# A change to a kernel

A Trainium2 kernel in raw Bass. Each change is traced through the code before it is run; then its result is given, and at the end why.

## The inputs

From the reference program:

~~~python
D_MODEL = 1024
BATCH = 1
SEQ = 128
DEPTH = 2
DEC_BATCH = 1
DEC_SEQ = 256
PAST_LEN = 128
GRID_W = 64
N_MIXERS = 2
N_ATTN_LAYERS = (DEPTH + 1) // 2
N_FOURIER_LAYERS = DEPTH // 2
N_HEADS = 8
HEAD_DIM = 64
V_DIM = 2 * HEAD_DIM
Q_WIDTH = N_HEADS * 2 * HEAD_DIM
K_WIDTH = N_HEADS * 2 * HEAD_DIM
V_WIDTH = N_HEADS * V_DIM
QKV_WIDTH = Q_WIDTH + K_WIDTH + V_WIDTH
ROPE_BASE = 10000.0
Q_BLOCK = 128
N_FOURIER_GROUPS = 8
FOURIER_GROUP_DIM = D_MODEL // N_FOURIER_GROUPS
N_EXPERT_GROUPS = 4
EXPERTS_PER_GROUP = 8
N_EXPERTS = N_EXPERT_GROUPS * EXPERTS_PER_GROUP
D_EXPERT = 256
TOP_K_IN_GROUP = 2
N_MOD = 6
LN_EPS = 1e-5
DEEPNORM_ALPHA = (2.0 * DEPTH) ** 0.25
DEEPNORM_BETA = (8.0 * DEPTH) ** -0.25
kernel_name = "hybrid_diffattn_fnet_hmoe_diffusion_step"
_drawn_inputs = setup_inputs
def setup_inputs(seed: int = 0) -> dict:
    key = jax.random.key(seed)
    ks = jax.random.split(key, 24)
    f32 = jnp.float32
    d = D_MODEL
    def nrm(k, shape, scale):
        return jax.random.normal(k, shape, f32) * scale
    return {
        "x_prompt": nrm(ks[0], (BATCH, SEQ, d), 1.0),
        "x_sample": nrm(ks[1], (DEC_BATCH, DEC_SEQ, d), 1.0),
        "cache_k": nrm(ks[2], (DEC_BATCH, N_ATTN_LAYERS, PAST_LEN, N_HEADS, 2 * HEAD_DIM), 1.0),
        "cache_v": nrm(ks[3], (DEC_BATCH, N_ATTN_LAYERS, PAST_LEN, N_HEADS, V_DIM), 1.0),
        "c": nrm(ks[4], (DEC_BATCH, d), 1.0),
        "c_ctx": nrm(ks[5], (d,), 1.0),
        "w_ada": nrm(ks[6], (DEPTH, d, N_MOD * d), d ** -0.5),
        "b_ada": nrm(ks[7], (DEPTH, N_MOD * d), 0.02),
        "ln_gain": 1.0 + nrm(ks[8], (DEPTH, 2, d), 0.02),
        "ln_bias": nrm(ks[9], (DEPTH, 2, d), 0.02),
        "w_qkv": nrm(ks[10], (N_ATTN_LAYERS, d, QKV_WIDTH), d ** -0.5),
        "w_attn_out": nrm(ks[11], (N_ATTN_LAYERS, V_WIDTH, d), V_WIDTH ** -0.5 * DEEPNORM_BETA),
        "lambda_q1": nrm(ks[12], (N_ATTN_LAYERS, HEAD_DIM), 0.1),
        "lambda_k1": nrm(ks[13], (N_ATTN_LAYERS, HEAD_DIM), 0.1),
        "lambda_q2": nrm(ks[14], (N_ATTN_LAYERS, HEAD_DIM), 0.1),
        "lambda_k2": nrm(ks[15], (N_ATTN_LAYERS, HEAD_DIM), 0.1),
        "subln_gain": 1.0 + nrm(ks[16], (N_ATTN_LAYERS, V_DIM), 0.02),
        "w_fourier_out": nrm(ks[17], (N_FOURIER_LAYERS, d, d), d ** -0.5 * DEEPNORM_BETA),
        "w_router_group": nrm(ks[18], (DEPTH, d, N_EXPERT_GROUPS), d ** -0.5),
        "w_router_expert": nrm(ks[19], (DEPTH, d, N_EXPERTS), d ** -0.5),
        "w_expert_gate": nrm(ks[20], (DEPTH, N_EXPERTS, d, D_EXPERT), d ** -0.5),
        "w_expert_up": nrm(ks[21], (DEPTH, N_EXPERTS, d, D_EXPERT), d ** -0.5),
        "w_expert_down": nrm(ks[22], (DEPTH, N_EXPERTS, D_EXPERT, d), D_EXPERT ** -0.5 * DEEPNORM_BETA),
    }
def setup_inputs(seed=0):
    import zlib
    import numpy as np
    out = dict(_drawn_inputs(seed))
    spreads = {}
    factors = {'lambda_q1': 3.578, 'lambda_q2': 8.0, 'lambda_k2': 3.019, 'subln_gain': 5.857}
    for name, (base, spread) in spreads.items():
        noise = np.random.default_rng([zlib.crc32(name.encode()), seed]).standard_normal(out[name].shape)
        drawn = base * np.exp(spread * noise) if base else spread * noise
        out[name] = __import__('jax').numpy.asarray(drawn.astype(out[name].dtype))
    for name, factor in factors.items():
        out[name] = (out[name] * factor).astype(out[name].dtype)
    return out
~~~

## The kernel

This version passes the check below. Parts that the changes do not touch are left out, as marked.

~~~python
import math
from contextlib import ExitStack
import numpy as np
import concourse.bass as bass
from concourse import mybir
F32 = mybir.dt.float32
I32 = mybir.dt.int32
U32 = mybir.dt.uint32
ALU = mybir.AluOpType
ACT = mybir.ActivationFunctionType
AX = mybir.AxisListType.X
P = 128
D = 1024
KC = D // P
TILES = 3
TOK = TILES * P
HEADS = 8
HD = 64
NMOD = 6
GROUPS, PER_GROUP = 4, 8
EXPERTS = GROUPS * PER_GROUP
FE = 256
CAP = 64
PAIRS = EXPERTS // 2
PASSES = TOK // CAP
NLOG = GROUPS + EXPERTS
SLOTS = 4
# ... lines 28 to 33 left out
ADA_UNITS = NMOD * D // 512
# ... lines 35 to 38 left out
for _u in range(4):
    UNITS += [("qkv", 0, _u)] + _rest[3 * _u:3 * _u + 3]
UNITS += [("out", 0, 0), ("out", 0, 1)]
MOE_BASE = [len(UNITS)]
UNITS += [("expert", 0, e) for e in range(EXPERTS)]
UNITS += [("ada", 1, u) for u in range(4, ADA_UNITS)] + [("out", 1, 0), ("out", 1, 1)]
# ... lines 45 to 51 stand in the diff
    _sum[_n % SLOTS] += 16 * DMAS[_kind]
    LANDED.append(_sum[_n % SLOTS])
_C = {}
_at = 0
for _name, _w in (("ident", P), ("tri", P), ("ones", P), ("sel", 8 * P), ("cos", 2 * HD), ("sin", 2 * HD),
# ... lines 57 to 61 left out
def constants():
# ... lines 63 to 92 left out
    cp, sp = dft(P, 1.0 / P)
    cl, sl = dft(2 * P, (2 * P * P) ** -0.5)
    lat = np.stack([cl, -sl], 1).reshape(2, P, 2, 2 * P).transpose(1, 0, 2, 3)
    table = np.concatenate([cc, sc, cp, -sp, lat.reshape(P, -1)], 1)
    ids = np.arange(P)[:, None, None] + P * np.arange(TILES)[None, None, :] + TOK * np.arange(2)[None, :, None]
    empty = np.full((P, PASSES * PAIRS), INVALID)
    ints = np.concatenate([ids.reshape(P, -1), empty], 1)
    return {"k_rows": c.astype(np.float32), "k_dft": table.astype(np.float32), "k_ints": ints.astype(np.int32)}
class Memory:
    def __init__(self, nc, ctx):
        def sb(name, shape, dt=F32):
            return ctx.enter_context(nc.sbuf_tensor(name, shape, dt))
        self.ring = sb("ring", [P, SLOTS, SLOT])
# ... lines 106 to 109 left out
        self.rows = sb("k_rows_sb", [P, NCONST])
        self.ints = sb("k_ints_sb", [P, 6 + PASSES * PAIRS], I32)
        self.wr = sb("wr", [P, 2, KC, NLOG])
        self.cond = sb("cond", [2 * KC, P])
        self.silu = sb("silu", [P, KC, 32])
        self.col = sb("col", [P, 2, 2, 4, 2])
        self.lams = sb("lams", [P, 8])
        self.gain8 = sb("gain8", [P, P])
# ... lines 118 to 131 left out
        self.slot = sb("slot", [P, 6], I32)
        self.words_f = sb("words_f", [P, 2])
        self.words = sb("words", [P, 2], I32)
        self.table = sb("table", [P, 8 * PAIRS], I32)
        self.source = sb("source", [P, 8 * PAIRS], I32)
        self.gidx = sb("gidx", [P, 2], I32)
        self.sidx = sb("sidx", [P, 2], I32)
        K = 256
        self.arena = a = sb("arena", [P, 50 * K])
        def view(at, size):
            return a[:, int(at * K):int(at * K) + size]
        self.qkv = [view(9 * b, TILES * QK_W).rearrange("p (t n) -> p t n", t=TILES) for b in range(2)]
# ... lines 144 to 147 left out
        self.ctxk = view(25.5, D)
        self.ctxv = view(29.5, D)
        self.p = [[view(33.5 + 3 * b + 1.5 * j, TOK) for j in range(2)] for b in range(2)]
        self.pdT = [view(39.5 + 1.5 * b, TOK) for b in range(2)]
        self.lam = view(33.5, 4 * HD).rearrange("p (n d) -> p n d", n=4)
# ... lines 153 to 173 left out
        self.further = small(PAIRS)
# ... lines 175 to 179 left out
        self.gates = view(30, 2 * D).rearrange("p (i n) -> p i n", i=2)
        self.gb = view(38, 2 * D).rearrange("p (i n) -> p i n", i=2)
        self.G = [view(4 * b, D) for b in range(2)]
        self.GT = [view(8 + 4 * b, D).rearrange("p (c s) -> p c s", c=KC) for b in range(2)]
        self.sil = [view(16 + b, FE) for b in range(2)]
# ... lines 185 to 190 stand in the diff
        self.fT = self.h[:, :, :].rearrange("p t n -> p (t n)").rearrange("p (k n) -> p k n", k=KC)
    def const(self, name):
        return self.rows[:, _C[name][0]:_C[name][1]]
    def unit(self, n):
        return self.ring[:, n % SLOTS, :]
def bc(ap, shape):
    return ap.to_broadcast(shape)
def build(nc, A):
    ctx = ExitStack()
    with ctx:
        mem = Memory(nc, ctx)
        bank = mem.bank
        ident = mem.const("ident")
        sems = {}
        def sem(name):
            if name not in sems:
                sems[name] = ctx.enter_context(nc.semaphore(name))
            return sems[name]
# ... lines 209 to 218 stand in the diff
        norm_ready = sem("norm_ready")
        t8_ps, t8_act, t8_dve = sem("t8_ps"), sem("t8_act"), sem("t8_dve")
        qkv_ps, qkv_sb, rope_done = sem("qkv_ps"), sem("qkv_sb"), sem("rope_done")
        kv_stored = [sem(f"kv_stored{b}") for b in range(2)]
        qkT_ps, qT_sb, kT_sb = sem("qkT_ps"), sem("qT_sb"), sem("kT_sb")
        score_ps, nb_done, exp_done = sem("score_ps"), sem("nb_done"), sem("exp_done")
        pd_done, pdT_ps, pdT_sb, pv_ps, o_done = (sem(n) for n in ("pd_done", "pdT_ps", "pdT_sb", "pv_ps", "o_done"))
        lam_done, o_raw = sem("lam_done"), sem("o_raw")
        gate_ps, gate_sb = sem("gate_ps"), sem("gate_sb")
        proj_ps, proj_used = sem("proj_ps"), sem("proj_used")
        gb_in, gb_used = sem("gb_in"), sem("gb_used")
        rows_ps = sem("rows_ps")
        h_stored = [sem(f"h_stored{l}") for l in range(2)]
        logits_ps, route_in, route_out, pos_ps, msum_done = (
            sem(n) for n in ("logits_ps", "route_in", "route_out", "pos_ps", "msum_done"))
        slot_done, ids_out, table_in, source_done, words_done, mlp_end = (
            sem(n) for n in ("slot_done", "ids_out", "table_in", "source_done", "words_done", "mlp_end"))
        dft_in, chan_ps, chan_act, chan_dve = sem("dft_in"), sem("chan_ps"), sem("chan_act"), sem("chan_dve")
        four_ps, four_act, four_dve = sem("four_ps"), sem("four_act"), sem("four_dve")
        y_in = [sem(f"y_in{t}") for t in range(TILES)]
        x_done, out_done, lam_prod = sem("x_done"), sem("out_done"), sem("lam_prod")
# ... lines 240 to 248 stand in the diff
            eng.wait_ge(words_done, l + 1)
            with eng.Fori(0, 2) as half:
                word = eng.value_load(mem.words[0:1, bass.ds(half, 1)], min_val=0, max_val=(1 << 24) - 1)
                with eng.Fori(0, PAIRS // 4) as it:
                    for b in range(2):
                        n = half * (PAIRS // 2) + it * 2 + b
                        first(n, b, half * (PAIRS // 4) + it)
                        times = eng.snap((word >> (it * 6 + 3 * b)) & 7, min_val=0, max_val=PASSES - 1)
                        with eng.If(times > 0):
                            with eng.Fori(0, times) as r:
                                body(n, b, r + 1, eng.snap(further[eng]))
                                eng.reg_add(further[eng], further[eng], 1)
                        if start is not None:
                            start(n, b)
        further = {}
        block = ctx.enter_context(nc.Block())
        T8_LN = [0, 3]
        T8_O = 1
        T8_ROUTE = [2, 4]
        def wait_unit(eng, n):
            eng.wait_ge(landed[n % SLOTS], LANDED[n])
        ADA_ORDER = [n for n, unit in enumerate(UNITS) if unit[0] == "ada"]
        def wait_used(eng, n):
            kind, l, u = UNITS[n]
            if kind == "ada":
                eng.wait_ge(ada_ps, ADA_ORDER.index(n) + 1)
            elif kind == "qkv":
                eng.wait_ge(qkv_ps, 6 * u + 6)
# ... lines 277 to 283 stand in the diff
            eng.wait_ge(t8_act, 4 * (use + 1))
# ... lines 285 to 299 stand in the diff
                    wait_used(sp, n - SLOTS)
                dst, done = mem.unit(n), landed[n % SLOTS]
                if kind == "ada":
                    sp.dma_start(dst[:, 0:KC * 512].rearrange("p (k n) -> p k n", k=KC),
                                 A["w_ada"][l].rearrange("(k p) n -> p k n", p=P)[:, :, 512 * u:512 * u + 512]
                                 ).then_inc(done, 16)
                elif kind == "qkv":
                    w = A["w_qkv"][0].rearrange("(k p) n -> p k n", p=P)
                    for part in range(3):
                        sp.dma_start(dst.rearrange("p (k n) -> p k n", k=KC)[:, :, 256 * part:256 * part + 256],
                                     w[:, :, D * part + 256 * u:D * part + 256 * u + 256]).then_inc(done, 16)
                elif kind == "out":
                    w = A["w_attn_out"][0] if l == 0 else A["w_fourier_out"][0]
                    sp.dma_start(dst[:, 0:KC * 512].rearrange("p (k n) -> p k n", k=KC),
# ... lines 314 to 337 stand in the diff
        @block.gpsimd
        def _(pool):
            chain = [0]
            def link(ins):
                chain[0] += 1
                ins.then_inc(pool_chain, 1)
# ... lines 344 to 369 stand in the diff
            for u in range(4):
                buf = mem.qkv[u % 2]
# ... lines 372 to 392 left out
            def value(x):
                return x if isinstance(x, int) else pool.snap(x)
            further[pool] = pool.alloc_register("further")
            pool.reg_mov(further[pool], 0)
# ... lines 397 to 412 stand in the diff
                pool.indirect_dma_start(y_dram[l],
                                        bass.IndirectOffsetOnAxis(ap=mem.sidx[:, b:b + 1].bitcast(U32), axis=0),
                                        mem.O[b], None, bounds_check=out_bound, oob_is_err=False
                                        ).then_inc(S["scattered"], 16)
# ... lines 417 to 423 stand in the diff
                    pool.indirect_dma_start(t_dram[l],
                                            bass.IndirectOffsetOnAxis(ap=mem.slot[:, c:c + 1].bitcast(U32), axis=0),
                                            mem.ints[:, c:c + 1], None, bounds_check=table_bound,
                                            oob_is_err=False).then_inc(ids_out, 16)
                for b in range(2):
                    pool.memset(mem.G[b], 0.0).then_inc(g_clear, 1)
                pool.wait_ge(g_clear, 2 * (l + 1))
# ... lines 431 to 445 stand in the diff
            for b in range(2):
                pool.wait_ge(kv_stored[b], 64)
        @block.tensor
        def _(pe):
            count = {"ada": 0}
            def ada(n, to):
                wait_unit(pe, n)
                if count["ada"] >= 1:
                    pe.wait_ge(ada_done, count["ada"])
# ... lines 455 to 462 left out
            def columns(l):
                for u in range(4):
                    last = pe.transpose(bank[3][:, P * u:P * u + P], mem.m[:, l, u, :], ident)
                last.then_inc(col_ps, 1)
# ... lines 467 to 487 left out
            pe.wait_ge(cond_in, 32)
            pe.wait_ge(rows_in, 16)
            pe.transpose(bank[0][:, 0:2 * KC], mem.cond[:, :], mem.const("ident")[0:2 * KC, 0:2 * KC]).then_inc(cond_ps, 1)
# ... lines 491 to 497 stand in the diff
            pe.wait_ge(col_done, 1)
            t8(mem.h)
            def qkv_group(u, g):
                n = AT["qkv", 0, u]
                i = 6 * u + g
                t, half = (1, 2, 0)[g // 2], g % 2
# ... lines 504 to 512 left out
            def head_transposes(head):
# ... lines 514 to 517 left out
                pe.wait_ge(ada_done, count["ada"])
# ... lines 519 to 525 left out
                pe.transpose(bank[4][:, TOK:TOK + P], mem.ctxk[:, P * head:P * head + P], ident).then_inc(qkT_ps, 1)
# ... lines 527 to 557 left out
            wait_t8(pe, T8_LN[0])
            pe.wait_ge(ctx_in, 32)
# ... lines 560 to 576 left out
            pv(STEPS - 1)
            pe.wait_ge(o_done, STEPS)
            pe.wait_ge(ada_done, 16)
# ... lines 580 to 590 stand in the diff
                pe.wait_ge(S["gt_dve"], n + 1)
                for done, value in landings:
                    pe.wait_ge(done, value)
                for c in range(KC):
                    for e in range(2):
                        w = mem.ring[:, slots[e], 0:4 * D].rearrange("p (g k n) -> p g k n", g=2, k=KC)[:, :, c, :]
                        last = pe.matmul(bank[b][64 * e:64 * e + 64, :].rearrange("p (g n) -> p g n", g=2),
                                         mem.GT[b][:, c, 64 * e:64 * e + 64], w,
                                         start=(c == 0), stop=(c == KC - 1))
                last.then_inc(S["u_ps"], 1)
            def act_transposes(S, n, b):
                pe.wait_ge(S["act"], n + 1)
                for f in range(2):
# ... lines 604 to 611 stand in the diff
                    for f in range(2):
                        for e in range(2):
                            w = mem.ring[:, slots[e], 4 * D:].rearrange("p (k n) -> p k n", k=2)
                            last = pe.matmul(bank[5 + half][64 * e:64 * e + 64, :],
                                             mem.actT[b][:, f, 64 * e:64 * e + 64],
                                             w[:, f, 512 * half:512 * half + 512], start=(f == 0), stop=(f == 1))
                last.then_inc(S["d_ps"], 1)
            def mlp(l):
                S, base = main[l], MOE_BASE[l]
# ... lines 621 to 638 stand in the diff
                spread(l, 2, 0, (bank[6], bank[7])).then_inc(gate_ps, 1)
                project(l, srcT, 0)
                pe.wait_ge(gate_sb, 4 * l + 1)
                spread(l, 2, 1, (bank[6], bank[7])).then_inc(gate_ps, 1)
                project(l, srcT, 1)
            def expert_input(l):
                pe.wait_ge(proj_used, 6 * (l + 1))
                pe.wait_ge(gate_sb, 4 * l + 2)
                for i in range(2):
                    spread(l, 4, i, (bank[4 * i], bank[4 * i + 1]))
                    spread(l, 3, i, (bank[4 * i + 2], bank[4 * i + 3])).then_inc(rows_ps, 1)
# ... lines 650 to 655 stand in the diff
                                         mem.wr[:, l, k, :], start=(k == 0), stop=(k == KC - 1))
                last.then_inc(logits_ps, 1)
# ... lines 658 to 675 left out
            pe.wait_ge(norm_ready, 9)
            pe.wait_ge(col_done, 2)
            t8(mem.h)
            wait_t8(pe, T8_LN[1])
# ... lines 680 to 705 left out
            pe.wait_ge(four_act, KC // 2)
            pe.wait_ge(four_dve, KC // 2)
            pe.wait_ge(ada_done, 2 * ADA_UNITS)
# ... lines 709 to 712 left out
        def _(act):
            def t8_evict(use, l=None):
                for k in range(0, KC, 2):
                    act.wait_ge(t8_ps, KC * use + k + 1)
                    if l is None:
                        last = nc.scalar.copy(mem.hT[:, k, :], bank[k][:, 0:TOK])
                    else:
                        for i, (lo, hi) in enumerate(((0, P), (P, TOK))):
                            last = nc.scalar.activation(mem.hT[:, k, lo:hi], bank[k][:, lo:hi], ACT.Identity,
                                                        bias=mem.col[:, 0, k // 4, k % 4, i:i + 1],
                                                        scale=mem.col[:, 1, k // 4, k % 4, i:i + 1])
                    last.then_inc(t8_act, 1)
            def gate_evict(n, i, banks):
                act.wait_ge(gate_ps, n)
                nc.scalar.copy(mem.gates[:, i, :], mem.psum[:, 512 * banks:512 * banks + D]).then_inc(gate_sb, 1)
            def load_norm(idx):
                if idx >= 1:
# ... lines 730 to 743 stand in the diff
                    if u >= 1 and s % 3 == 0:
                        act.wait_ge(qkT_ps, g // 3 + 1)
# ... lines 746 to 753 left out
                    if u < 4:
                        i = 6 * u + s
                        t, half = (1, 2, 0)[s // 2], s % 2
# ... lines 757 to 763 left out
            def gt_evict(S, n, b):
                act.wait_ge(S["gt_ps"], n + 1)
                nc.scalar.copy(mem.GT[b][:, 0:4, :], bank[2].rearrange("p (c s) -> p c s", c=4)
                               ).then_inc(S["gt_act"], 1)
            def silu(S, n, b):
                act.wait_ge(S["u_ps"], n + 1)
                nc.scalar.activation(mem.sil[b], bank[b][:, 0:FE], ACT.Silu).then_inc(S["sil"], 1)
            def o_evict(S, n, b):
                act.wait_ge(S["d_ps"], n + 1)
                act.wait_ge(S["o_free"], n + 1)
                nc.scalar.copy(mem.O[b][:, 0:512], bank[5]).then_inc(S["o_act"], 1)
            further[act] = act.alloc_register("further")
            act.reg_mov(further[act], 0)
            act.sem_inc(extra["o_act"], 1)
            def expert_input(l):
                for t in range(TILES):
                    act.wait_ge(norm_ready, 6 * l + 4 + t)
                    act.dma_start(h_dram[l][P * t:P * t + P, :], mem.h[:, t, :]).then_inc(h_stored[l], 16)
# ... lines 782 to 790 left out
                act.dma_start(mem.table[:, 0:PASSES * PAIRS].rearrange("p (r n) -> p r n", r=PASSES),
                              t_dram[l].rearrange("(r p n) o -> p r (n o)", r=PASSES, p=P)).then_inc(table_in, 16)
            def mlp(l):
# ... lines 794 to 808 stand in the diff
                                  ).then_inc(y_in[t], 16)
                if l == 0:
                    act.dma_start(mem.dft, A["k_dft"]).then_inc(dft_in, 16)
# ... lines 812 to 816 left out
            act.wait_ge(col_done, 2)
# ... lines 818 to 837 left out
        def _(dve):
# ... lines 839 to 853 left out
            def normalise(src, dst, done=None):
                for t in range(TILES):
                    for i in range(2):
                        last = V.bn_stats(mem.stats[:, t, i, :], src[:, t, 512 * i:512 * i + 512])
                link(last)
                for t in range(TILES):
                    last = V.bn_aggr(mem.mv[:, t, :], mem.stats[:, t, :, :].rearrange("p i n -> p (i n)"))
                link(last)
                link(V.tensor_scalar(mem.rs_v[:, :], mem.mv[:, :, 1], EPS, None, ALU.add))
                inverse_sqrt(mem.rstd[:, :])
                for t in range(TILES):
                    last = V.tensor_scalar(dst[:, t, :], src[:, t, :], mem.mv[:, t, 0:1], mem.rstd[:, t:t + 1],
                                           ALU.subtract, ALU.mult)
                    if done is not None:
                        last.then_inc(done, 1)
                if done is None:
                    link(last)
            def ada_add(n):
                l, u = UNITS[n][1:]
                src = bank[7 if l == 1 and u >= 4 else 3][:, 0:P]
                ada_count[0] += 1
                dve.wait_ge(ada_ps, ada_count[0])
                V.tensor_tensor(mem.m[:, l, u, :], mem.m[:, l, u, :], src, ALU.add).then_inc(ada_done, 1)
            def columns(l):
                dve.wait_ge(col_ps, l + 1)
                link(V.tensor_copy(mem.col[:, :, :, :, :].rearrange("p s u j i -> p (s u j) i"),
                                   bank[3].rearrange("p (c r) -> p c r", r=32)[:, :, 0:2]))
                V.tensor_scalar(mem.col[:, 1], mem.col[:, 1], 1.0, None, ALU.add).then_inc(col_done, 1)
            def t8_evict(use, l=None):
                for k in range(1, KC, 2):
                    dve.wait_ge(t8_ps, KC * use + k + 1)
                    if l is None:
                        last = V.tensor_copy(mem.hT[:, k, :], bank[k][:, 0:TOK])
                    else:
                        for i, (lo, hi) in enumerate(((0, P), (P, TOK))):
                            last = V.tensor_scalar(mem.hT[:, k, lo:hi], bank[k][:, lo:hi],
# ... lines 890 to 896 stand in the diff
                                       accum_out=mem.lams[:, i:i + 1]).then_inc(lam_prod, 1)
                dve.wait_ge(lam_prod, i + 1)
            link(V.tensor_scalar(mem.gain8[:, :], mem.gain8[:, :], 1.0 - LAM_INIT, None, ALU.mult))
            dve.wait_ge(lam_done, 1)
# ... lines 901 to 914 stand in the diff
                for j in range(2):
                    last = V.reduce_max(mem.mx[:, g % 2, j:j + 1], bank[5 + j][:, 0:w], AX)
# ... lines 917 to 967 left out
            def post_norm(idx, done=None):
# ... lines 969 to 973 left out
                for t in range(TILES):
                    last = V.tensor_tensor(mem.x[:, t, :], mem.x[:, t, :], mem.gb[:, 1, :], ALU.add)
                    if done is not None:
                        last.then_inc(done, 1)
# ... lines 978 to 980 left out
            def mixer_output(l):
                for half in range(2):
                    for t in range(TILES):
                        i = 0 if t == 0 else 1
                        dve.wait_ge(gate_sb, 4 * l + 1 + i)
                        dve.wait_ge(proj_ps, 6 * l + 3 * half + t + 1)
                        V.tensor_tensor(mem.tmp[:, t, 512 * half:512 * half + 512], bank[3 * half + t],
                                        mem.gates[:, i, 512 * half:512 * half + 512], ALU.mult).then_inc(proj_used, 1)
# ... lines 989 to 1000 left out
            def route(l):
# ... lines 1002 to 1037 left out
                base = bc(mem.const("slotbase").unsqueeze(1), [P, TILES, EXPERTS])
# ... lines 1039 to 1046 left out
                V.tensor_copy(mem.words[:, :], mem.words_f[:, :]).then_inc(words_done, 1)
# ... lines 1048 to 1059 left out
                V.tensor_copy(mem.slot[:, :], mem.r6[:, 4]).then_inc(slot_done, 1)
# ... lines 1061 to 1064 left out
                V.tensor_copy(mem.source[:, 0:PASSES * PAIRS], mem.table_g).then_inc(source_done, 1)
            def expert_input(l):
                normalise(mem.x, mem.h)
                for t in range(TILES):
# ... lines 1069 to 1072 left out
                    V.tensor_tensor(mem.h[:, t, :], mem.h[:, t, :], mem.psum[:, 2048 * i + D:2048 * i + 2 * D], ALU.add
                                    ).then_inc(norm_ready, 1)
                t8_evict(T8_ROUTE[l])
                route(l)
            def gt_evict(S, n, b):
                dve.wait_ge(S["gt_ps"], n + 1)
                V.tensor_copy(mem.GT[b][:, 4:8, :], bank[3].rearrange("p (c s) -> p c s", c=4)
                              ).then_inc(S["gt_dve"], 1)
            def up_times(S, n, b):
                dve.wait_ge(S["sil"], n + 1)
                V.tensor_tensor(mem.act[b], mem.sil[b], bank[b][:, FE:2 * FE], ALU.mult).then_inc(S["act"], 1)
            def at_evict(S, n, b):
                dve.wait_ge(S["at_ps"], n + 1)
                V.tensor_copy(mem.actT[b], bank[4][:, 0:2 * P].rearrange("p (f s) -> p f s", f=2)
                              ).then_inc(S["at_sb"], 1)
            def o_evict(S, n, b):
                dve.wait_ge(S["d_ps"], n + 1)
                dve.wait_ge(S["o_free"], n + 1)
                V.tensor_copy(mem.O[b][:, 512:D], bank[6]).then_inc(S["o_dve"], 1)
            further[dve] = dve.alloc_register("further")
            dve.reg_mov(further[dve], 0)
            dve.sem_inc(extra["o_dve"], 1)
# ... lines 1095 to 1106 stand in the diff
                    dve.wait_ge(y_in[t], 16 * (l + 1))
                    y0, y1 = mem.Y[:, t, 0, :], mem.Y[:, t, 1, :]
                    link(V.tensor_scalar(y0, y0, mem.w[:, 0, t:t + 1], None, ALU.mult))
# ... lines 1110 to 1123 left out
            dve.wait_ge(col_done, 2)
# ... lines 1125 to 1159 left out
~~~

## The check

Each version is built for the chip and then run in the instruction-level simulator with its race detector on. The run must end, and the outputs must be finite and agree with the reference within bounds. A version can fail by a data race, a semaphore race, a deadlock, NaN or inf, wrong values, a read of memory that it has not written, or a refusal by the build. The simulator fills memory that was never written with NaN and refuses most reads of bytes that still belong to an earlier tile.

## Change 1, to the kernel above

~~~diff
--- before.py
+++ after.py
@@ -45,7 +45,7 @@
 MOE_BASE.append(len(UNITS))
 UNITS += [("expert", 1, e) for e in range(EXPERTS)]
 AT = {unit: n for n, unit in enumerate(UNITS)}
-DMAS = {"ada": 1, "qkv": 3, "out": 1, "expert": 3}
+DMAS = {"ada": 1, "qkv": 3, "out": 1, "expert": 2}
 LANDED = []
 _sum = [0] * SLOTS
 for _n, (_kind, _, _) in enumerate(UNITS):
@@ -185,6 +185,7 @@
         self.act = [view(18 + b, FE) for b in range(2)]
         self.actT = [view(20 + b, 2 * P).rearrange("p (f s) -> p f s", f=2) for b in range(2)]
         self.O = [view(22 + 4 * b, D) for b in range(2)]
+        self.GX = view(46, D)
         self.Y = view(0, TILES * 2 * D).rearrange("p (t k n) -> p t k n", t=TILES, k=2)
         self.psum = ctx.enter_context(nc.psum_tensor("psum", [P, 8 * 512], F32))
         self.bank = [self.psum[:, 512 * b:512 * b + 512] for b in range(8)]
@@ -209,10 +210,11 @@
         h_dram = [nc.dram_tensor(f"h_scratch{l}", (TOK, D), F32).ap() for l in range(2)]
         y_dram = [nc.dram_tensor(f"y_scratch{l}", (2 * TOK, D), F32).ap() for l in range(2)]
         t_dram = [nc.dram_tensor(f"table_scratch{l}", (PASSES * PAIRS * P, 1), I32).ap() for l in range(2)]
-        cond_in, rows_in, router_in, x_in, lam_in, ctx_in = (
-            sem(n) for n in ("cond_in", "rows_in", "router_in", "x_in", "lam_in", "ctx_in"))
+        cond_in, rows_in, router_in, x_in, lam_in, ctx_in, ints_in = (
+            sem(n) for n in ("cond_in", "rows_in", "router_in", "x_in", "lam_in", "ctx_in", "ints_in"))
         bias_in, zeroed, table_clear = sem("bias_in"), sem("zeroed"), sem("table_clear")
         landed = [sem(f"slot_landed{i}") for i in range(SLOTS)]
+        down_landed = [sem(f"down_landed{i}") for i in range(SLOTS)]
         cond_ps, silu_done = sem("cond_ps"), sem("silu_done")
         ada_ps, ada_done = sem("ada_ps"), sem("ada_done")
         col_ps, col_done = sem("col_ps"), sem("col_done")
@@ -240,9 +242,11 @@
         g_clear, turns = sem("g_clear"), sem("turns")
         dve_chain, act_chain, pool_chain = sem("dve_chain"), sem("act_chain"), sem("pool_chain")
         def moe_sems(tag):
-            names = ("gidx", "gathered", "gt_ps", "gt_act", "gt_dve", "u_ps", "sil", "act", "at_ps", "at_sb", "d_ps",
+            names = ("gidx", "sidx", "gt_ps", "gt_act", "gt_dve", "u_ps", "sil", "act", "at_ps", "at_sb", "d_ps",
                      "o_act", "o_dve", "scattered", "o_free")
-            return {n: sem(f"{n}_{tag}") for n in names}
+            each = {n: sem(f"{n}_{tag}") for n in names}
+            each["gathered"] = [sem(f"gathered_{tag}_{b}") for b in range(2)]
+            return each
         main = [moe_sems(f"main{l}") for l in range(2)]
         extra = moe_sems("extra")
         def passes(eng, l, S, first, body, start=None):
@@ -277,7 +281,7 @@
             elif kind == "out":
                 eng.wait_ge(proj_ps, 6 * l + 3 * u + 3)
             elif u // 2 < PAIRS - 1:
-                eng.wait_ge(main[l]["gt_ps"], u // 2 + 2)
+                eng.wait_ge(main[l]["gt_ps"], u // 2 + 3)
             else:
                 eng.wait_ge(mlp_end, l + 1)
         def wait_t8(eng, use):
@@ -285,15 +289,15 @@
             eng.wait_ge(t8_dve, 4 * (use + 1))
         @block.sync
         def _(sp):
-            for i, src in enumerate((A["c_ctx"].rearrange("(k p) -> k p", p=P),
-                                     A["c"].rearrange("b (k p) -> (b k) p", p=P))):
-                sp.dma_start(mem.cond[KC * i:KC * i + KC, :], src).then_inc(cond_in, 16)
             sp.dma_start(mem.rows[:, :], A["k_rows"]).then_inc(rows_in, 16)
-            def load_expert(slot, l, e, done):
-                for part, name in enumerate(("w_expert_gate", "w_expert_up", "w_expert_down")):
+            def load_gate_up(slot, l, e):
+                for part, name in enumerate(("w_expert_gate", "w_expert_up")):
                     sp.dma_start(mem.ring[:, slot, part * 2 * D:(part + 1) * 2 * D],
                                  A[name][l][bass.ds(e, 1)].rearrange("o (p k) n -> p (o k n)", p=P)
-                                 ).then_inc(done, 16)
+                                 ).then_inc(landed[slot], 16)
+            def load_down(slot, l, e):
+                sp.dma_start(mem.ring[:, slot, 4 * D:], A["w_expert_down"][l][bass.ds(e, 1)].rearrange(
+                    "o (p k) n -> p (o k n)", p=P)).then_inc(down_landed[slot], 16)
             def load(n):
                 kind, l, u = UNITS[n]
                 if n >= SLOTS:
@@ -314,24 +318,40 @@
                                  w.rearrange("(k p) n -> p k n", p=P)[:, :, 512 * u:512 * u + 512]
                                  ).then_inc(done, 16)
                 else:
-                    load_expert(n % SLOTS, l, u, done)
+                    load_gate_up(n % SLOTS, l, u)
+                    load_down(n % SLOTS, l, u)
+            further[sp] = sp.alloc_register("further")
+            sp.reg_mov(further[sp], 0)
             for n in range(2):
                 load(n)
-            for t in range(TILES):
-                src = A["x_prompt"][0] if t == 0 else A["x_sample"][0][(t - 1) * P:t * P, :]
-                sp.dma_start(mem.x[:, t, :], src).then_inc(x_in, 16)
             for n in range(2, MOE_BASE[0]):
                 load(n)
             for l in range(2):
                 base = MOE_BASE[l]
                 for n in range(base, base + SLOTS):
                     load(n)
-                with sp.Fori(1, PAIRS // 2) as it:
-                    for q in range(SLOTS):
-                        e = sp.snap(it * 4 + q)
-                        n = sp.snap(it * 2 + q // 2)
-                        sp.wait_ge(main[l]["gt_ps"], n)
-                        load_expert((base + q) % SLOTS, l, e, landed[(base + q) % SLOTS])
+                sp.wait_ge(words_done, l + 1)
+                for half in range(2):
+                    word = sp.value_load(mem.words[0:1, half:half + 1], min_val=0, max_val=(1 << 24) - 1)
+                    with sp.Fori(0, PAIRS // 4 - half) as it:
+                        for b in range(2):
+                            n = half * (PAIRS // 2) + it * 2 + b
+                            times = sp.snap((word >> (it * 6 + 3 * b)) & 7, min_val=0, max_val=PASSES - 1)
+                            first_done = sp.snap(n + 1)
+                            sp.reg_add(further[sp], further[sp], times)
+                            all_done = sp.snap(further[sp])
+                            slots = [(base + 2 * b + e) % SLOTS for e in range(2)]
+                            experts = [sp.snap(2 * n + 4 + e) for e in range(2)]
+                            sp.wait_ge(main[l]["u_ps"], first_done)
+                            with sp.If(times > 0):
+                                sp.wait_ge(extra["u_ps"], all_done)
+                            for e in range(2):
+                                load_gate_up(slots[e], l, experts[e])
+                            sp.wait_ge(main[l]["d_ps"], first_done)
+                            with sp.If(times > 0):
+                                sp.wait_ge(extra["d_ps"], all_done)
+                            for e in range(2):
+                                load_down(slots[e], l, experts[e])
                 if l == 0:
                     for n in range(base + EXPERTS, MOE_BASE[1]):
                         load(n)
@@ -344,26 +364,14 @@
                 pool.wait_ge(pool_chain, chain[0])
             pool.memset(mem.silu[:, :, :], 0.0).then_inc(zeroed, 1)
             pool.memset(mem.m[:, :, :, :], 0.0).then_inc(zeroed, 1)
-            pool.dma_start(mem.ints[:, :], A["k_ints"]).then_inc(lam_in, 16)
             pool.wait_ge(zeroed, 2)
-            for l in range(2):
-                for i in range(2):
-                    for j in range(4):
-                        pool.dma_start(mem.m[32 * j + i:32 * j + i + 1, l, :, :],
-                                       A["b_ada"][l:l + 1].rearrange("o (u j n) -> o u j n", u=ADA_UNITS, j=4)[:, :, j, :]
-                                       ).then_inc(bias_in, 16)
+            for i in range(2):
+                pool.dma_start(mem.m[i:i + 97:32, :, :, :].rearrange("j l u n -> j (l u) n"),
+                               A["b_ada"].rearrange("l (u j n) -> j (l u) n", u=ADA_UNITS, j=4)
+                               ).then_inc(bias_in, 16)
+            pool.dma_start(mem.ints[:, :], A["k_ints"]).then_inc(ints_in, 16)
             for l in range(2):
                 pool.dma_start(t_dram[l].rearrange("(p n) o -> p (n o)", p=P), A["k_ints"][:, 6:]).then_inc(table_clear, 16)
-            for n, name in enumerate(("lambda_q1", "lambda_k1", "lambda_q2", "lambda_k2")):
-                pool.dma_start(mem.lam[:, n, :], A[name][0].partition_broadcast(P)).then_inc(lam_in, 16)
-            pool.dma_start(mem.gain8[:, :], A["subln_gain"][0].partition_broadcast(P)).then_inc(lam_in, 16)
-            pool.dma_start(mem.ctxk, A["cache_k"][0, 0].rearrange("s h d -> s (h d)")).then_inc(ctx_in, 16)
-            pool.dma_start(mem.ctxv, A["cache_v"][0, 0].rearrange("s h d -> s (h d)")).then_inc(ctx_in, 16)
-            for l in range(2):
-                pool.dma_start(mem.wr[:, l, :, 0:GROUPS], A["w_router_group"][l].rearrange("(k p) n -> p k n", p=P)
-                               ).then_inc(router_in, 16)
-                pool.dma_start(mem.wr[:, l, :, GROUPS:], A["w_router_expert"][l].rearrange("(k p) n -> p k n", p=P)
-                               ).then_inc(router_in, 16)
             pool.wait_ge(rows_in, 16)
             cos = mem.const("cos").rearrange("p (t n) -> p t n", t=2)
             sin = mem.const("sin").rearrange("p (t n) -> p t n", t=2)
@@ -397,16 +405,18 @@
             row_bound = pool.snap(pool.to_reg(TOK - 1))
             out_bound = pool.snap(pool.to_reg(2 * TOK - 1))
             table_bound = pool.snap(pool.to_reg(PASSES * PAIRS * P - 1))
-            def gather(S, l, col, n, b):
+            def gather(S, l, col, n, b, rows):
                 pool.tensor_copy(mem.gidx[:, b:b + 1], mem.source[:, bass.ds(col, 1)]).then_inc(S["gidx"], 1)
-                pool.tensor_copy(mem.sidx[:, b:b + 1], mem.table[:, bass.ds(col, 1)]).then_inc(S["gidx"], 1)
-                pool.wait_ge(S["gidx"], value(2 * n + 2))
+                pool.wait_ge(S["gidx"], value(n + 1))
                 pool.sem_inc(turns, 1)
-                pool.indirect_dma_start(mem.G[b], None, h_dram[l],
+                pool.indirect_dma_start(rows, None, h_dram[l],
                                         bass.IndirectOffsetOnAxis(ap=mem.gidx[:, b:b + 1].bitcast(U32), axis=0),
-                                        bounds_check=row_bound, oob_is_err=False).then_inc(S["gathered"], 16)
-            def scatter(S, l, n, b):
-                n2, n16 = value(n + 2), value(16 * n + 16)
+                                        bounds_check=row_bound, oob_is_err=False
+                                        ).then_inc(S["gathered"][0 if S is extra else b], 16)
+            def scatter(S, l, col, n, b):
+                pool.tensor_copy(mem.sidx[:, b:b + 1], mem.table[:, bass.ds(col, 1)]).then_inc(S["sidx"], 1)
+                n1, n2, n16 = value(n + 1), value(n + 2), value(16 * n + 16)
+                pool.wait_ge(S["sidx"], n1)
                 pool.wait_ge(S["o_act"], n2)
                 pool.wait_ge(S["o_dve"], n2)
                 pool.sem_inc(turns, 1)
@@ -417,7 +427,7 @@
                 pool.wait_ge(S["scattered"], n16)
             for l in range(2):
                 S = main[l]
-                pool.wait_ge(lam_in, 16 * 6)
+                pool.wait_ge(ints_in, 16)
                 pool.wait_ge(table_clear, 32)
                 pool.wait_ge(slot_done, l + 1)
                 for c in range(6):
@@ -431,15 +441,17 @@
                 pool.wait_ge(h_stored[l], 16 * TILES)
                 pool.wait_ge(source_done, l + 1)
                 pool.sem_inc(S["o_free"], 2)
-                gather(S, l, 0, 0, 0)
+                for b in range(2):
+                    gather(S, l, b, b, b, mem.G[b])
                 def first(n, b, it):
                     pool.wait_ge(S["gt_ps"], value(n + 1))
-                    gather(S, l, n + 1, n + 1, 1 - b)
-                    scatter(S, l, n, b)
+                    gather(S, l, n + 2, n + 2, b, mem.G[b])
+                    scatter(S, l, n, n, b)
                 def body(n, b, r, k):
+                    pool.wait_ge(S["gathered"][b], value(16 * (n // 2 + 2)))
                     pool.sem_inc(extra["o_free"], 1)
-                    gather(extra, l, r * PAIRS + n, k, b)
-                    scatter(extra, l, k, b)
+                    gather(extra, l, r * PAIRS + n, k, b, mem.GX)
+                    scatter(extra, l, r * PAIRS + n, k, b)
                 def after(n, b):
                     pool.sem_inc(S["o_free"], 1)
                 passes(pool, l, S, first, body, after)
@@ -491,7 +503,6 @@
             pe.wait_ge(silu_done, 2)
             for u in range(4):
                 ada(AT["ada", 0, u], 3)
-            pe.wait_ge(router_in, 64)
             pe.wait_ge(ada_done, 4)
             columns(0)
             pe.wait_ge(norm_ready, 3)
@@ -580,11 +591,11 @@
             t8(mem.h)
             further[pe] = pe.alloc_register("further")
             pe.reg_mov(further[pe], 0)
-            def gt(S, n, b):
-                pe.wait_ge(S["gathered"], 16 * n + 16)
+            def gt(S, gathers, b, rows):
+                pe.wait_ge(S["gathered"][b], 16 * gathers)
                 for c in range(KC):
                     last = pe.transpose(bank[2 + c // 4][:, P * (c % 4):P * (c % 4) + P],
-                                        mem.G[b].rearrange("p (d c) -> p c d", c=KC)[:, c, :], ident)
+                                        rows.rearrange("p (d c) -> p c d", c=KC)[:, c, :], ident)
                 last.then_inc(S["gt_ps"], 1)
             def gate_up(S, n, b, slots, landings):
                 pe.wait_ge(S["gt_act"], n + 1)
@@ -604,8 +615,10 @@
                     last = pe.transpose(bank[4][:, P * f:P * f + P],
                                         mem.act[b].rearrange("p (d f) -> p f d", f=2)[:, f, :], ident)
                 last.then_inc(S["at_ps"], 1)
-            def down(S, n, b, slots):
+            def down(S, n, b, slots, landings):
                 pe.wait_ge(S["at_sb"], n + 1)
+                for done, value in landings:
+                    pe.wait_ge(done, value)
                 pe.wait_ge(S["o_act"], n + 1)
                 pe.wait_ge(S["o_dve"], n + 1)
                 for half in range(2):
@@ -621,18 +634,21 @@
                 def first(n, b, it):
                     units = [base + 2 * b + e for e in range(2)]
                     slots = [x % SLOTS for x in units]
-                    gt(S, n, b)
-                    gate_up(S, n, b, slots, [(landed[x % SLOTS], 48 * it + LANDED[x]) for x in units])
+                    gate_up(S, n, b, slots, [(landed[x % SLOTS], 32 * it + LANDED[x]) for x in units])
+                    gt(S, it + 1 + b, 1 - b, mem.G[1 - b])
                     act_transposes(S, n, b)
-                    down(S, n, b, slots)
+                    down(S, n, b, slots, [(down_landed[i], 16 * (it + 1 + l * EXPERTS // SLOTS)) for i in slots])
                 def body(n, b, r, k):
                     slots = [(base + 2 * b + e) % SLOTS for e in range(2)]
-                    gt(extra, k, b)
+                    pe.wait_ge(S["gt_act"], n + 2)
+                    pe.wait_ge(S["gt_dve"], n + 2)
+                    gt(extra, k + 1, 0, mem.GX)
                     gate_up(extra, k, b, slots, [])
                     act_transposes(extra, k, b)
                     pe.wait_ge(S["o_act"], n + 2)
                     pe.wait_ge(S["o_dve"], n + 2)
-                    down(extra, k, b, slots)
+                    down(extra, k, b, slots, [])
+                gt(S, 1, 0, mem.G[0])
                 passes(pe, l, S, first, body)
                 pe.drain().then_inc(mlp_end, 1)
             def mixer_output(l, srcT):
@@ -650,6 +666,7 @@
                 pe.wait_ge(norm_ready, 6 * (l + 1))
                 t8(mem.h)
                 wait_t8(pe, T8_ROUTE[l])
+                pe.wait_ge(router_in, 64)
                 for t in range(TILES):
                     for k in range(KC):
                         last = pe.matmul(bank[0][:, NLOG * t:NLOG * t + NLOG], mem.hT[:, k, P * t:P * t + P],
@@ -730,14 +747,30 @@
                     act.wait_ge(gb_used, idx)
                 for i, name in enumerate(("ln_gain", "ln_bias")):
                     act.dma_start(mem.gb[:, i, :], A[name][idx // 2, idx % 2].partition_broadcast(P)).then_inc(gb_in, 16)
+            for i, src in enumerate((A["c_ctx"].rearrange("(k p) -> k p", p=P),
+                                     A["c"].rearrange("b (k p) -> (b k) p", p=P))):
+                act.dma_start(mem.cond[KC * i:KC * i + KC, :], src).then_inc(cond_in, 16)
+            for t in range(TILES):
+                src = A["x_prompt"][0] if t == 0 else A["x_sample"][0][(t - 1) * P:t * P, :]
+                act.dma_start(mem.x[:, t, :], src).then_inc(x_in, 16)
+            for n, name in enumerate(("lambda_q1", "lambda_k1", "lambda_q2", "lambda_k2")):
+                act.dma_start(mem.lam[:, n, :], A[name][0].partition_broadcast(P)).then_inc(lam_in, 16)
+            act.dma_start(mem.gain8[:, :], A["subln_gain"][0].partition_broadcast(P)).then_inc(lam_in, 16)
+            act.dma_start(mem.ctxk, A["cache_k"][0, 0].rearrange("s h d -> s (h d)")).then_inc(ctx_in, 16)
+            act.dma_start(mem.ctxv, A["cache_v"][0, 0].rearrange("s h d -> s (h d)")).then_inc(ctx_in, 16)
+            for l in range(2):
+                act.dma_start(mem.wr[:, l, :, 0:GROUPS], A["w_router_group"][l].rearrange("(k p) n -> p k n", p=P)
+                              ).then_inc(router_in, 16)
+                act.dma_start(mem.wr[:, l, :, GROUPS:], A["w_router_expert"][l].rearrange("(k p) n -> p k n", p=P)
+                              ).then_inc(router_in, 16)
             act.wait_ge(cond_ps, 1)
             act.wait_ge(zeroed, 2)
             for i in range(2):
                 nc.scalar.activation(mem.silu[:, :, i], bank[0][:, KC * i:KC * i + KC], ACT.Silu).then_inc(silu_done, 1)
+            act.wait_ge(col_done, 1)
+            t8_evict(T8_LN[0], 0)
             act.wait_ge(lam_prod, 2)
             nc.scalar.activation(mem.lams[:, 2:4], mem.lams[:, 0:2], ACT.Exp).then_inc(lam_done, 1)
-            act.wait_ge(col_done, 1)
-            t8_evict(T8_LN[0], 0)
             for u in range(5):
                 for s in range(6):
                     g = 6 * (u - 1) + s
@@ -794,15 +827,18 @@
                 S = main[l]
                 act.sem_inc(S["o_act"], 1)
                 def first(n, b, it):
-                    gt_evict(S, n, b)
                     silu(S, n, b)
+                    gt_evict(S, n + 1, 1 - b)
                     o_evict(S, n, b)
                 def body(n, b, r, k):
                     gt_evict(extra, k, b)
                     silu(extra, k, b)
                     o_evict(extra, k, b)
+                gt_evict(S, 0, 0)
                 passes(act, l, S, first, body)
-                act.wait_ge(S["gathered"], 16 * (PAIRS + 1))
+                for b in range(2):
+                    act.wait_ge(S["gathered"][b], 16 * (PAIRS // 2 + 1))
+                act.wait_ge(S["gt_dve"], PAIRS + 1)
                 act.wait_ge(S["o_free"], PAIRS + 2)
                 for t in range(TILES):
                     act.dma_start(mem.Y[:, t, :, :], y_dram[l].rearrange("(k t p) n -> t p k n", k=2, p=P)[t]
@@ -890,7 +926,15 @@
                                                    mem.col[:, 1, k // 4, k % 4, i:i + 1],
                                                    mem.col[:, 0, k // 4, k % 4, i:i + 1], ALU.mult, ALU.add)
                     last.then_inc(t8_dve, 1)
-            dve.wait_ge(lam_in, 16 * 6)
+            dve.wait_ge(x_in, 48)
+            normalise(mem.x, mem.h, norm_ready)
+            dve.wait_ge(bias_in, 16 * 2)
+            for u in range(4):
+                ada_add(AT["ada", 0, u])
+            columns(0)
+            dve.wait_ge(col_done, 1)
+            t8_evict(T8_LN[0], 0)
+            dve.wait_ge(lam_in, 16 * 5)
             for i in range(2):
                 V.tensor_tensor_reduce(out=mem.lamtmp, in0=mem.lam[:, 2 * i, :], in1=mem.lam[:, 2 * i + 1, :],
                                        scale=1.0, scalar=0.0, op0=ALU.mult, op1=ALU.add,
@@ -901,14 +945,6 @@
             link(V.tensor_tensor(mem.lams[:, 4:5], mem.lams[:, 3:4], mem.lams[:, 2:3], ALU.subtract))
             link(V.tensor_scalar(mem.lams[:, 5:6], mem.lams[:, 4:5], -LAM_INIT, None, ALU.add))
             neg_lam = mem.lams[:, 5:6]
-            dve.wait_ge(x_in, 48)
-            normalise(mem.x, mem.h, norm_ready)
-            dve.wait_ge(bias_in, 16 * 16)
-            for u in range(4):
-                ada_add(AT["ada", 0, u])
-            columns(0)
-            dve.wait_ge(col_done, 1)
-            t8_evict(T8_LN[0], 0)
             def maximum(g):
                 w = P if g % 3 == 0 else TOK
                 dve.wait_ge(score_ps, g + 1)
@@ -1095,12 +1131,18 @@
             def mlp(l):
                 S = main[l]
                 dve.sem_inc(S["o_dve"], 1)
-                def work(S, n, b):
-                    gt_evict(S, n, b)
+                def first(n, b, it):
                     up_times(S, n, b)
+                    gt_evict(S, n + 1, 1 - b)
                     at_evict(S, n, b)
                     o_evict(S, n, b)
-                passes(dve, l, S, lambda n, b, it: work(S, n, b), lambda n, b, r, k: work(extra, k, b))
+                def body(n, b, r, k):
+                    gt_evict(extra, k, b)
+                    up_times(extra, k, b)
+                    at_evict(extra, k, b)
+                    o_evict(extra, k, b)
+                gt_evict(S, 0, 0)
+                passes(dve, l, S, first, body)
             def combine(l):
                 for t in range(TILES):
                     i = 0 if t == 0 else 1
~~~

### Trace

1. The hunks in order.
- `DMAS["expert"]` 3→2: changes `LANDED`.
- New arena view `GX = view(46, D)`.
- New semaphores `ints_in`, `down_landed[4]`, `sidx`; `gathered` becomes one per `b`.
- `wait_used` expert threshold `u//2+2`→`u//2+3`.
- SP: `cond` and `x` loads leave; expert load splits into gate/up (`landed`) and down (`down_landed`); prefetch loop waits on `words_done`, `u_ps`, `d_ps`.
- Pool: bias load becomes 2 DMAs on `mem.m[i:i+97:32]`; `ints` on `ints_in`; other loads leave.
- Pool gather/scatter: `sidx` copy moves into scatter; gathers run two ahead; extras go to `GX`.
- PE: `router_in` wait moves; `gt` runs one pair ahead; `down` waits `down_landed`.
- ACT: takes the moved loads; `t8_evict` before `Exp`; `gt_evict` one ahead; new tail waits.
- DVE: normalise/ada block before lambda block; `bias_in` 32, `lam_in` 80; `gt_evict` one ahead.

2. Semaphore count. `moe_sems` gives 15+2 = 17, three sets 51, against 45 before; with five more the growth is 11. The visible names total near 125, below the 256 on the core, of which some are reserved.

3. `GX` placement. K = 256 floats; `view(46, D)` covers 46K to 50K, ending exactly at `50 * K`. `O[1]` is 26–30, `gates` 30–38, `gb` 38–46. Views in lines 153 to 179 are left out, `table_g` and `dft` among them. `GX` gets no memset, unlike `mem.G[b]`. Rows with an INVALID index are skipped by `oob_is_err=False`, so they keep old arena bytes. The transposes then read all 128 partitions. This happens only under `times > 0`, that is, an expert with more than `CAP = 64` tokens; 768 assignments over 32 experts average 24. Whether it triggers depends on the data, and who wrote 46K–50K earlier is not printed. A possible unwritten read.

4. Bias DMA. `m[i:i+97:32]` yields partitions i, i+32, i+64, i+96: four, matching `j=4`. The partition step stands in dim 0, which is where the Trainium skill page "DMA: Bandwidth & Descriptors" says the descriptor generator takes partitions from. Two DMAs × 16 = 32 = `bias_in, 16 * 2`. `lam_in`: 4 lambdas + `gain8` = 5 DMAs = 80. `ints_in` 16, waited before the `ids_out` scatters. All counts agree.

5. Prologue order. PE waits `cond_in` 32, now from ACT's first DMAs, which wait on nothing. DVE: `columns(0)`, `t8_evict`, then `lam_prod`; ACT: `col_done`, `t8_evict`, `lam_prod`, `Exp`, `lam_done`. DVE's `t8_evict` needs `t8_ps` from PE, which needs `norm_ready` 3 and `col_done` 1, both from DVE earlier. No cycle. `mem.lam` aliases `mem.p[0]`; the lambda reads precede DVE's `maximum`, which the exp writes follow through `nb_done` by name (lines left out). `router_in` 64 stands before the first `mem.wr` read.

6. Landing counts. Each slot takes 8 experts per layer. `landed`: 32 per expert, wait `32*it + LANDED[x]`, consistent with `DMAS = 2`. `down_landed`: `l * EXPERTS // SLOTS = 8l`; l=0 waits 16…128, l=1 144…256. SP loop: half 0 `Fori(0,4)` n=0..7, half 1 `Fori(0,3)` n=8..13, experts 2n+4+e = 4..31. Next gate/up load of a slot waits `u_ps >= n+1`, which follows PE's `landed` wait for pair n; likewise `d_ps`. No threshold is met by a later load. SP skips `times` for n=14, 15, so `further[sp]` can undercount in layer 1 if those pairs overflow in layer 0: a possible weak wait.

7. `wait_used`. `gt_ps` for pair m+1 is issued before `down(m)`; `gt` of pair m+2 (count m+3) follows it on PE. For u=28, 29: `u//2 = 14`, threshold 17; PE issues 1+16 = 17 `gt` calls. Reached. It does not cover extra passes of pair 15's predecessor differently from before, since body(14) precedes first(15).

8. Main gathers. Pool: G[0]←col 0, G[1]←col 1, then first(n) waits `gt_ps >= n+1` (gt of pair n done reading G[n%2]) and gathers col n+2 into G[b]. `gathered[b]` for pair m must reach 16·(m//2+1). PE first(n): b=0, it=0: G[1], 16·1, pair 1; b=1, it=0: G[0], 16·2, pair 2; n=15: it=7, G[0], 16·9, col 16 gathered at n=14. Each reaches 144 = `16*(PAIRS//2+1)`. The next gather on a semaphore waits `gt_ps`, which follows PE's wait. `gidx[:, b]` rewrite at first(n) follows `gt_ps >= n+1`, hence gather n landed. Closed. `gidx` count: threshold n+1 with argument n+2 gives n+3 = 2 + (n+1) copies.

9. `sidx`. Copy in scatter(n); previous reader is scatter(n−2), ended by `wait_ge(S["scattered"], n16)`. Count n+1 matches.

10. Banks 2, 3 and `GT` on the main path. PE gate_up(n) waits `gt_act`, `gt_dve >= n+1`, so banks 2, 3 of pair n are evicted before gt(n+1). ACT writes GT[1−b] after `gt_ps >= n+2`, which PE raises after gate_up(n), itself after gate_up(n−1), the last reader of GT[1−b]; the Trainium skill page "PSUM — Partial Sum Buffer" states matmuls complete in program order. Bank b: gate_up(n) overwrites pair n−2's; `act_transposes(n-2)` waited `act >= n-1`. Bank 4: act_transposes(n) follows down(n−1), which waited `at_sb`. Banks 5, 6: `o_act >= n+1` with the +1 preset. All closed.

11. Progress. PE gt(n+1) needs the gather from pool first(n−1), which needs only `gt_ps >= n` and scatter(n−2). `o_evict(n)` needs `o_free >= n+1`: preset 2 plus one per finished pair. ACT order silu, gt_evict, o_evict follows PE's u_ps, gt_ps, d_ps; DVE likewise. No cycle.

12. Extra passes. Pool waits `gathered[b] >= 16*(n//2+2)` before reusing `gidx[:, b]`. PE waits `gt_act`, `gt_dve >= n+2` before banks 2, 3. Extra eviction writes GT[b], leaving pair n+1 in GT[1−b]. `GX` reuse follows scatter(k−1), after `d_ps`.

13. Tail. `Y` covers 0–24K: G, GT, sil, act, actT, part of O[0]. ACT waits both `gathered` 144, `gt_dve >= 17`, `o_free >= 18`; its own gt_evict(16) writes GT[0] (8–12K) and raises `gt_act` 17, which ACT does not wait on before the `Y` DMA. Is it ordered otherwise? After it ACT runs o_evict(15), raising `o_act` 17; pool's scatter(15) waits that, then raises `o_free` 18. The Trainium skill page "PSUM — Partial Sum Buffer" gives ScalarE a strict FIFO queue; the later copy's completion carries the order. PE's gt(16) read of G[0] is covered by `gt_dve >= 17`. Layer 1 memsets of G follow `slot_done` 2, long after.

14. Weighing. Every main-path count agrees and no fault is certain. Possible faults need an overflowing expert: unwritten `GX` rows first, the `further[sp]` undercount second. The riskiest new access is the `Y` load over G and GT, closed by `act.wait_ge(S["gt_dve"], PAIRS + 1)` and `act.wait_ge(S["o_free"], PAIRS + 2)`. The forecast is a pass, with moderate confidence.

Verdict before the run: it passes the check (chance of passing: 57 in 100).

### Result

The version produced NaN or inf.

~~~text
NonfiniteError: psum has 60416 nan elements, 92.1875%
~~~

## Trying a fix

Step 3 found it: `GX` gets no memset. The 60416 NaNs equal 4 transposes × 128 partitions × 118 columns, 92.1875% of one bank, so likely an overflow pass gathered 10 valid rows and left 118 unwritten. `GX` needs the clearing that `mem.G` receives, before any gather.

~~~diff
--- before.py
+++ after.py
@@ -438,5 +438,6 @@
                 for b in range(2):
                     pool.memset(mem.G[b], 0.0).then_inc(g_clear, 1)
-                pool.wait_ge(g_clear, 2 * (l + 1))
+                pool.memset(mem.GX, 0.0).then_inc(g_clear, 1)
+                pool.wait_ge(g_clear, 3 * (l + 1))
                 pool.wait_ge(h_stored[l], 16 * TILES)
                 pool.wait_ge(source_done, l + 1)
~~~

Three memsets per layer match `3 * (l + 1)`, and that wait precedes every gather, so skipped rows hold zeros or earlier finite rows. Layer 1's memset follows the last extra scatter. Two risks remain: a left-out view that still uses 46K to 50K, and the `further[sp]` undercount of step 6 if pairs 14 or 15 overflow in layer 0. Neither is shown by the message, so a pass is likely. Chance of passing: 77 in 100.

The patched version passed the check.

The run confirms that clearing `GX` closes the fault; the patched version was not run on a chip. The patch cures it, and gives up only one more memset ahead of each layer's gathers. The view feared at 46K to 50K was a guess at left-out lines. The `further[sp]` sum still skips pairs 14 and 15: a second place to mend, which the pass does not prove safe.

## Why change 1 failed

By the check's rule, memory never written holds NaN, and a gather with `oob_is_err=False` writes only the rows whose index is in bounds. A buffer that is then read whole needs an earlier writer for every row. Before the change the extra passes gathered into `mem.G[b]`, which `pool.memset(mem.G[b], 0.0)` had cleared.

Harm on a chip is not settled: skipped rows likely stay in their own output partitions and are dropped at the scatter's bounds check.

The trace in hindsight. Step 3 found the place, then discounted it: "768 assignments over 32 experts average 24". A mean says nothing of the busiest expert. The printed `expert_input` adds rows built by `spread(l, 3, i, ...)` for only two values of `i`, so 256 tokens share one shift ahead of the router, which likely skews the load.

Step 3 also left "A possible unwritten read" unfollowed; the transposes carry the NaN fill into PSUM, where the check meets it. Step 14 listed it first and still forecast a pass, naming the `Y` load as the riskiest access.

Step 13 took ScalarE's strict FIFO queue as completion order, which the cited page states only for matmuls. Step 2's total is low: the printed names make 135 semaphores after the change and 124 before it, still below the 256 on the core, of which some are reserved.

The `further[sp]` undercount of step 6 remains in the patched version, whose bound `PAIRS // 4 - half` is unchanged; that version passed the check with it, and no run isolates its effect.

To carry over. When a change points a gather with `oob_is_err=False` at a new buffer that is later read whole, check that every row of the new one has an earlier writer, as the memset gave the old buffer. An overflow branch such as `times > 0` is to be traced as taken; an average load does not rule it out.
